# A change to a kernel

A Trainium2 kernel in Tile. Each change is traced through the code before it is run; then its result is given, and at the end why.

## The inputs

From the reference program:

~~~python
D_MODEL = 1024
BATCH = 1
SEQ = 256
DEPTH = 2
D_PLE = 256
D_POOL = 512
D_CONV = D_MODEL - D_POOL
POOL_WINDOWS = (2, 4, 8, 16)
N_POOL_GROUPS = len(POOL_WINDOWS)
POOL_GROUP_DIM = D_POOL // N_POOL_GROUPS
CONV_WIDTH = 31
D_IN_PROJ = D_POOL + 2 * D_CONV
D_FF_DENSE = 2816
N_EXPERTS = 8
TOP_K = 2
D_FF_EXPERT = 3584
N_DENSE = (DEPTH + 1) // 2
N_MOE = DEPTH // 2
DEEPNORM_ALPHA = (2.0 * DEPTH) ** 0.25
DEEPNORM_BETA = (8.0 * DEPTH) ** -0.25
LN_EPS = 1e-5
kernel_name = "hybrid_pool_conformer_moe_deepnorm"
_drawn_inputs = setup_inputs
def setup_inputs(seed: int = 0) -> dict:
    key = jax.random.key(seed)
    ks = iter(jax.random.split(key, 32))
    f32 = jnp.float32
    def nrm(shape, scale):
        return jax.random.normal(next(ks), shape, f32) * scale
    def gain(shape):
        return 1.0 + nrm(shape, 0.02)
    L = DEPTH
    return {
        "x": nrm((BATCH, SEQ, D_MODEL), 1.0),
        "p": nrm((DEPTH, BATCH, SEQ, D_PLE), 1.0),
        "w_in": nrm((L, D_MODEL, D_IN_PROJ), D_MODEL ** -0.5),
        "pool_w": nrm((L, N_POOL_GROUPS, POOL_GROUP_DIM, POOL_GROUP_DIM), POOL_GROUP_DIM ** -0.5),
        "pool_scale": gain((L, D_POOL)),
        "conv_w": nrm((L, CONV_WIDTH, D_CONV), CONV_WIDTH ** -0.5),
        "conv_b": nrm((L, D_CONV), 0.02),
        "conv_ln_g": gain((L, D_CONV)),
        "conv_ln_b": nrm((L, D_CONV), 0.02),
        "conv_pw": nrm((L, D_CONV, D_CONV), D_CONV ** -0.5),
        "w_out": nrm((L, D_MODEL, D_MODEL), DEEPNORM_BETA * D_MODEL ** -0.5),
        "ln1_g": gain((L, D_MODEL)),
        "ln1_b": nrm((L, D_MODEL), 0.02),
        "dense_w1": nrm((N_DENSE, D_MODEL, D_FF_DENSE), D_MODEL ** -0.5),
        "dense_w3": nrm((N_DENSE, D_MODEL, D_FF_DENSE), D_MODEL ** -0.5),
        "dense_w2": nrm((N_DENSE, D_FF_DENSE, D_MODEL), DEEPNORM_BETA * D_FF_DENSE ** -0.5),
        "router_w": nrm((N_MOE, D_MODEL, N_EXPERTS), D_MODEL ** -0.5),
        "exp_w1": nrm((N_MOE, N_EXPERTS, D_MODEL, D_FF_EXPERT), D_MODEL ** -0.5),
        "exp_w3": nrm((N_MOE, N_EXPERTS, D_MODEL, D_FF_EXPERT), D_MODEL ** -0.5),
        "exp_w2": nrm((N_MOE, N_EXPERTS, D_FF_EXPERT, D_MODEL), DEEPNORM_BETA * D_FF_EXPERT ** -0.5),
        "ln2_g": gain((L, D_MODEL)),
        "ln2_b": nrm((L, D_MODEL), 0.02),
        "ple_gate_w": nrm((L, D_MODEL, D_MODEL), D_MODEL ** -0.5),
        "ple_w": nrm((L, D_PLE, D_MODEL), DEEPNORM_BETA * D_PLE ** -0.5),
    }
def setup_inputs(seed=0):
    import zlib
    import numpy as np
    out = dict(_drawn_inputs(seed))
    spreads = {}
    factors = {'pool_scale': 7.327, 'conv_b': 5.899, 'conv_ln_g': 7.109, 'conv_ln_b': 8.0}
    for name, (base, spread) in spreads.items():
        noise = np.random.default_rng([zlib.crc32(name.encode()), seed]).standard_normal(out[name].shape)
        drawn = base * np.exp(spread * noise) if base else spread * noise
        out[name] = __import__('jax').numpy.asarray(drawn.astype(out[name].dtype))
    for name, factor in factors.items():
        out[name] = (out[name] * factor).astype(out[name].dtype)
    return out
~~~

## The kernel

This version passes the check below. Parts that the changes do not touch are left out, as marked.

~~~python
from contextlib import ExitStack
import numpy as np
import concourse.bass as bass
import concourse.tile as tile
from concourse import mybir
from concourse._compat import with_exitstack
F32 = mybir.dt.float32
F32R = mybir.dt.float32r
I32 = mybir.dt.int32
AF = mybir.ActivationFunctionType
ALU = mybir.AluOpType
AX = mybir.AxisListType
PSUM = bass.MemoryType.PSUM
P = 128
D = 1024
S = 256
L = 2
KD = D // P
NPOOL = 512
NCONV = 512
TAPS = 31
NG = 4
POOL_WINDOWS = (2, 4, 8, 16)
DFF = 2816
DFE = 3584
NE = 8
FE = DFE // 512
ALPHA = (2.0 * L) ** 0.25
EPS = 1e-5
DENSE_CHUNKS = [(c * 512, min(512, DFF - c * 512)) for c in range((DFF + 511) // 512)]
ND = len(DENSE_CHUNKS)
SLOTS = 14
HL_PRE, HL_MOE = 10, 5
DIRECT = ("plw", "wo0", "pw", "ple")
DT = 20
V_CW, V_CB, V_PS = 0, 124, 128
NV = 132
C_ID, C_LT, C_ONE, C_IOTA, C_TIE = 0, 128, 256, 384, 512
NC_ = C_TIE + 64
class Weights:
    def __init__(self, nc, pool):
        self.nc, self.pool = nc, pool
        self.items, self.loads, self.names = [], [], {}
        self.loaded = self.made = 0
        self.hl, self.cap = HL_PRE, 0
    def add(self, name, src, k, n):
        direct = name[:-1] in DIRECT
        m = k if direct else 1024 // n
        for j in range(0, k, m):
            self.names.setdefault(name, []).append(len(self.items))
            self.items.append(dict(load=len(self.loads), at=j * n, k=m, n=n, direct=direct, done=False))
        self.loads.append((src, k * n))
    def slot(self, n, dt=F32):
        return self.pool.tile([P, 2048], dt, tag="w", name="w")[:, :n]
    def load(self, upto, pieces=1):
        while self.loaded < min(upto, len(self.loads)):
            src, n = self.loads[self.loaded]
            t = self.slot(n)
            for i in range(pieces):
                s = slice(i * n // pieces, (i + 1) * n // pieces)
                self.nc.sync.dma_start(t[:, s], src[:, s])
            self.loads[self.loaded] = t
            self.loaded += 1
    def live(self, direct):
        return sum(1 for it in self.items[:self.made] if it["direct"] == direct and not it["done"])
    def advance(self, least, rest=None):
        nc = self.nc
        rest = rest or nc.vector
        while self.made < len(self.items):
            it = self.items[self.made]
            if self.made > least and (self.made >= self.cap or not it["direct"] and self.live(False) >= self.hl):
                break
            assert it["direct"] or self.live(False) < self.hl
            self.load(it["load"] + 1)
            k, n, w = it["k"], it["n"], self.loads[it["load"]]
            w = w[:, it["at"]:it["at"] + k * n]
            v = lambda t: t.rearrange("p (k n) -> p k n", k=k)
            if it["direct"]:
                it["F"] = v(w)
            else:
                t = self.slot(2048, F32R)
                h, l = t[:, :k * n], t[:, 1024:1024 + k * n]
                nc.scalar.copy(h, w)
                rest.tensor_tensor(l, w, h.bitcast(F32), op=ALU.subtract)
                it["H"], it["L"] = v(h), v(l)
            self.made += 1
        nxt = self.items[self.made]["load"] if self.made < len(self.items) else len(self.loads)
        self.load(nxt + SLOTS - self.hl - self.live(True))
    def prepare(self, name, parts=None, rest=None):
        ids = self.names[name]
        self.advance(ids[len(ids) - 1 if parts is None else parts - 1], rest)
    def get(self, i):
        self.advance(i)
        return self.items[i]
    def one(self, name):
        return self.names[name][0], self.get(self.names[name][0])["F"]
    def done(self, i):
        self.items[i]["done"] = True
class Split:
    def __init__(self, h, l, f=None):
        self.h, self.l, self.f = h, l, f
    def __getitem__(self, key):
        return Split(*(None if t is None else t[key] for t in (self.h, self.l, self.f)))
@with_exitstack
def trunk(ctx: ExitStack, tc: tile.TileContext, a: dict, out: bass.AP):
    nc = tc.nc
    cp = ctx.enter_context(tc.tile_pool(name="cp", bufs=1))
    wp = ctx.enter_context(tc.tile_pool(name="wp", bufs=SLOTS))
    ap = ctx.enter_context(tc.tile_pool(name="ap", bufs=1))
    sm = ctx.enter_context(tc.tile_pool(name="sm", bufs=2))
    pacc = ctx.enter_context(tc.tile_pool(name="pacc", bufs=4, space=PSUM))
    pmm = ctx.enter_context(tc.tile_pool(name="pmm", bufs=4, space=PSUM))
    def acc(name):
        return pacc.tile([P, 512], F32, tag="acc", name=name)
    def mmt(name):
        return pmm.tile([P, 512], F32, tag="mm", name=name)
    def tl(tag, shape, dt=F32):
        return ap.tile([P] + shape, dt, tag=tag, name=tag)
    W = Weights(nc, wp)
    for l in range(L):
        for b in range(2):
            W.add(f"wg{b}{l}", a["w_gv"][l, 0, b], KD, 256)
            W.add(f"wv{b}{l}", a["w_gv"][l, 1, b], KD, 256)
        for k in range(2):
            W.add(f"wu{l}", a["w_u"][l, :, k * 2048:(k + 1) * 2048], 4, 512)
        W.add(f"plw{l}", a["w_small"][l, :, 2048:2560], 4, P)
        for c in range(2):
            W.add(f"wo0{l}", a["w_out"][l, c, :, 0:2048], 4, 512)
        for c in range(2):
            W.add(f"ple{l}", a["ple_w"][l, c], 2, 512)
        W.add(f"pw{l}", a["w_small"][l, :, 0:2048], 4, 512)
        for c in range(2):
            W.add(f"wo1{l}", a["w_out"][l, c, :, 2048:4096], 4, 512)
        def up_items(tag, w1, w3, nf):
            for t, src in (("w1", w1), ("w3", w3)):
                for b in range(0, KD * nf, 2048):
                    W.add(f"{t}{tag}", src[:, b:b + 2048], 2048 // nf, nf)
        def down_items(tag, w2, nf):
            for b in range(0, nf // P * D, 2048):
                W.add(f"w2{tag}", w2[:, b:b + 2048], 2, D)
        if l % 2 == 0:
            units = [(f"d{c}", a["dense_w1"][c], a["dense_w3"][c], a["dense_w2"][c], nf)
                     for c, (f0, nf) in enumerate(DENSE_CHUNKS)]
        else:
            units = [(f"e{e}_{c}", a["exp_w1"][e, c], a["exp_w3"][e, c], a["exp_w2"][e, c], 512)
                     for e in range(NE) for c in range(FE)]
        for i, (tag, w1, w3, w2, nf) in enumerate(units):
            up_items(tag, w1, w3, nf)
            if i:
                down_items(units[i - 1][0], units[i - 1][3], units[i - 1][4])
        down_items(units[-1][0], units[-1][3], units[-1][4])
        for c in range(2):
            for b in range(2):
                W.add(f"gate{c}{l}", a["ple_gate_w"][l, c, :, b * 2048:(b + 1) * 2048], 4, 512)
    def half(t, h):
        return t[:, :, h * P:(h + 1) * P]
    xF = tl("xF", [2, KD, P])
    nc.sync.dma_start(xF[:, 0], a["xT"][0])
    W.load(1, 2)
    nc.sync.dma_start(xF[:, 1], a["xT"][1])
    W.load(2, 2)
    con = cp.tile([P, NC_], F32, name="con")
    nc.sync.dma_start(con, a["con"])
    vec = cp.tile([P, L, NV], F32, name="vec")
    nc.sync.dma_start(vec, a["vec"])
    W.load(6)
    xr = [tl(f"xr{h}", [D]) for h in range(2)]
    ident = con[:, C_ID:C_ID + P]
    ltri = con[:, C_LT:C_LT + P]
    ones = con[:, C_ONE:C_ONE + P]
    iota = con[:, C_IOTA:C_IOTA + P]
    tie = con[:, C_TIE:C_TIE + 64].rearrange("p (e f) -> p e f", e=NE)
    neghalf = cp.tile([P, 1], F32, name="neghalf")
    nc.vector.memset(neghalf, -0.5)
    dummy = cp.tile([P, 1], F32, name="dummy")
    def table(func):
        nc.scalar.activation(dummy, neghalf, func)
    def split_into(dst, src):
        nc.scalar.copy(dst.h, src)
        nc.vector.tensor_sub(dst.l, src, dst.h.bitcast(F32))
        if dst.f is not None:
            nc.scalar.copy(dst.f, src)
    def new_xT(f=None):
        return [Split(tl(f"xH{h}", [KD, P], F32R), tl(f"xL{h}", [KD, P], F32R), None if f is None else f[:, h])
                for h in range(2)]
    def bank(t, n):
        return t[:, :n * P].rearrange("p (i t) -> p i t", i=n)
    def transposes(src, n):
        t = mmt("tr")
        for i in range(n):
            nc.tensor.transpose(t[:, i * P:(i + 1) * P], src[:, i * P:(i + 1) * P], ident)
        return bank(t, n)
    def to_xT(dst, src, c):
        split_into(dst[:, 4 * c:4 * c + 4, :], transposes(src[:, c * 512:(c + 1) * 512], 4))
    def mm(ps, x, it, cols, start, stop):
        if it["direct"]:
            nc.tensor.matmul(ps, x.f, it["F"][cols], start=start, stop=stop)
        else:
            wh, wl = it["H"][cols], it["L"][cols]
            nc.tensor.matmul(ps, x.h, wh, start=start, stop=False)
            nc.tensor.matmul(ps, x.h, wl, start=False, stop=False)
            nc.tensor.matmul(ps, x.l, wh, start=False, stop=stop)
    ALL = slice(None)
    def proj(ids, ps, x, k0=0, first=True, last=True, free=False):
        at = k0
        for n, i in enumerate(ids):
            it = W.get(i)
            for j in range(it["k"]):
                mm(ps[:, :it["n"]], x[:, at, :], it, (ALL, j), first and n == 0 and j == 0,
                   last and n == len(ids) - 1 and j == it["k"] - 1)
                at += 1
            if free:
                W.done(i)
    def both(name, pss, xs):
        ids = W.names[name]
        at = 0
        for n, i in enumerate(ids):
            for ps, x in zip(pss, xs):
                proj([i], ps, x, at, n == 0, n == len(ids) - 1, x is xs[-1])
            at += W.items[i]["k"]
    def norm_scalars(srcs):
        st = sm.tile([P, 2, 6], F32, tag="st", name="st")
        for i, s_ in enumerate(srcs):
            nc.vector.bn_stats(st[:, i], s_)
        mv = sm.tile([P, 2], F32, tag="mv", name="mv")
        nc.vector.bn_aggr(mv, st[:, :len(srcs)].rearrange("p a b -> p (a b)"))
        ve = sm.tile([P, 1], F32, tag="ve", name="ve")
        nc.vector.tensor_scalar_add(ve, mv[:, 1:2], EPS)
        rs = sm.tile([P, 1], F32, tag="rs", name="rs")
        nc.gpsimd.tensor_tensor(rs, ve, neghalf, op=ALU.pow)
        return mv[:, 0:1], rs
    def gains(l, name, n, tag, q=nc.gpsimd):
        r = []
        for s in "gb":
            t = tl(f"{tag}{s}", [n])
            q.dma_start(t, a[f"{name}_{s}"][l:l + 1, :].to_broadcast([P, n]))
            r.append(t)
        return r
    def norm_begin(x, psums):
        cs = [x[:, c * 512:(c + 1) * 512] for c in range(2)]
        if psums is not None:
            for c in range(2):
                nc.vector.scalar_tensor_tensor(cs[c], cs[c], ALPHA, psums[c], op0=ALU.mult, op1=ALU.add)
        return norm_scalars(cs)
    def norm_apply(gb, x, scalars, c):
        cs = slice(c * 512, (c + 1) * 512)
        mu, rs = scalars
        nc.vector.scalar_tensor_tensor(x[:, cs], x[:, cs], mu, gb[0][:, cs], op0=ALU.subtract, op1=ALU.mult)
        nc.vector.scalar_tensor_tensor(x[:, cs], x[:, cs], rs, gb[1][:, cs], op0=ALU.mult, op1=ALU.add)
    def norm(gb, x, psums):
        sc = norm_begin(x, psums)
        for c in range(2):
            norm_apply(gb, x, sc, c)
    def embedding(l, ple, pT, c, h):
        i = W.names[f"ple{l}"][c]
        w = W.get(i)["F"]
        ps = mmt("ps_ple")
        for k in range(2):
            nc.tensor.matmul(ps, pT[:, k, h * P:(h + 1) * P], w[:, k, :], start=k == 0, stop=k == 1)
        if h:
            W.done(i)
        return lambda: nc.scalar.copy(ple[h][:, c * 512:(c + 1) * 512], ps)
    def mixer(l, xT, xr, late):
# ... lines 264 to 274 left out
        pT = tl("pT", [2, S])
# ... lines 276 to 301 left out
        def taps(b, lo=0, hi=DT):
            n = TAPS - DT
            for t in range(lo, hi):
                for i in range(2):
                    tap(b, i, t)
                for u_ in range(t * n // DT, (t + 1) * n // DT):
                    for i in range(2):
                        tap(b, i, DT + u_)
            if hi == DT:
                for i in range(2):
                    nc.vector.tensor_add(yc[:, 2 * b + i], yc[:, 2 * b + i], part[b][:, i])
        def gate(b, h):
            pg = acc("ps_g")
            proj(W.names[f"wg{b}{l}"], pg, xT[h], free=h == 1)
            nc.scalar.activation(vb[b][h], pg[:, :256], AF.Sigmoid)
        def value(b, h):
            pv = acc("ps_v")
            proj(W.names[f"wv{b}{l}"], pv, xT[h], free=h == 1)
            return lambda: nc.vector.tensor_mul(vb[b][h], pv[:, :256], vb[b][h])
        def turn(b, h):
            nc.scalar.copy(vT[b][:, :, 32 + h * P:32 + (h + 1) * P], transposes(vb[b][h], 2))
# ... lines 323 to 343 left out
        ps = [acc("ps_u") for h in range(2)]
# ... lines 345 to 355 left out
        for g in range(NG):
            m = mw[g // 2][:, g % 2]
            ps = mmt("ps_d")
            nc.tensor.matmul(ps[:, :S], u[0][:, g * P:(g + 1) * P], m[:, 0:S], start=True, stop=False)
            nc.tensor.matmul(ps[:, P:S], u[1][:, g * P:(g + 1) * P], m[:, S:S + P], start=False, stop=True)
            nc.scalar.copy(catP[:, g, :], ps[:, :S])
        taps(1, 4, 8)
        for g in range(NG):
            ps = mmt("ps_y")
            nc.tensor.matmul(ps[:, :S], plw[:, g, :], catP[:, g, :], start=True, stop=True)
            nc.scalar.activation(catP[:, g, :], ps[:, :S], AF.Copy, scale=vec[:, l, V_PS + g:V_PS + g + 1])
        W.done(i)
        taps(1, 8)
        gb = gains(l, "ln1", D, "n")
        W.prepare(f"wo1{l}")
        mix = [[acc("ps_o") for c in range(2)] for h in range(2)]
        for c in range(2):
            i = W.names[f"wo0{l}"][c]
            for h in range(2):
                proj([i], mix[h][c], Split(None, None, half(catP, h)), last=False)
            W.done(i)
        ple = [tl(f"ple{h}", [D]) for h in range(2)]
        ts = []
        for h in range(2):
            t = mmt("ps_t")
            for ct in range(4):
                nc.tensor.transpose(t[:, ct * P:(ct + 1) * P], yc[:, ct, h * P:(h + 1) * P], ident)
            ts.append(t)
        catC = [Split(tl(f"gH{h}", [4, P], F32R), tl(f"gL{h}", [4, P], F32R)) for h in range(2)]
        sT, copies = [], []
        for h in range(2):
            copies.append(embedding(l, ple, pT, 0, h))
            mu, rs = norm_scalars([ts[h]])
            nc.vector.scalar_tensor_tensor(v[h], ts[h], mu, cgb[0], op0=ALU.subtract, op1=ALU.mult)
            nc.vector.scalar_tensor_tensor(v[h], v[h], rs, cgb[1], op0=ALU.mult, op1=ALU.add)
            nc.scalar.activation(v[h], v[h], AF.Silu)
            sT.append(tl(f"g{h}", [4, P]))
            nc.scalar.copy(sT[h], transposes(v[h], 4))
        ipw, pw = W.one(f"pw{l}")
        for f in copies:
            f()
        for h in range(2):
            ps = mmt("ps_pw")
            for m in range(4):
                for k in range(4):
                    nc.tensor.matmul(ps[:, m * P:(m + 1) * P], pw[:, k, m * P:(m + 1) * P], sT[h][:, k],
                                     start=k == 0, stop=k == 3)
            split_into(catC[h], bank(ps, 4))
        W.done(ipw)
        if l % 2 == 0:
            W.prepare("w1d0")
        def project(h):
            for c in range(2):
                proj(W.names[f"wo1{l}"][2 * c:2 * c + 2], mix[h][c], catC[h], first=False, free=h == 1)
        return gb, mix, project, ple, pT
    def silu(p1, nf, h):
        s_ = tl(f"s{h}", [512])
        nc.scalar.activation(s_[:, :nf], p1[:, :nf], AF.Silu)
        return s_
    def glu(s_, p3, nf, h, gate=None):
        g = tl(f"g{h}", [512])
        if gate is None:
            nc.vector.tensor_mul(g[:, :nf], p3[:, :nf], s_[:, :nf])
        else:
            nc.vector.scalar_tensor_tensor(g[:, :nf], p3[:, :nf], gate, s_[:, :nf], op0=ALU.mult, op1=ALU.mult)
        return g
    def hidden(g, nf, h):
        n = nf // P
        gT = Split(tl(f"gH{h}", [4, P], F32R), tl(f"gL{h}", [4, P], F32R))
        split_into(gT[:, :n, :], transposes(g, n))
        return gT
    def down(ids, accs, gT, first, last, free):
        for n, i in enumerate(ids):
            it = W.get(i)
            for c in range(2):
                mm(accs[c], gT[:, n, :], it, (ALL, 0, slice(c * 512, (c + 1) * 512)),
                   first and n == 0, last and n == len(ids) - 1)
            if free:
                W.done(i)
    def dense(l, xr, gb1, mix, project, ple, pT):
        xT = new_xT()
        project(0)
# ... lines 438 to 442 left out
        sc = norm_begin(xr[1], mix[1])
        copies = [embedding(l, ple, pT, 1, h) for h in range(2)]
        gs, prev = [None] * 2, [None] * 2
# ... lines 446 to 462 left out
        gb = gains(l, "ln2", D, "n")
        accs = [[acc("f") for _ in range(2)] for _ in range(2)]
        W.cap = W.names["w2d%d" % (ND - 1)][-1] + 1
# ... lines 466 to 481 left out
        gT = [None] * 2
# ... lines 483 to 491 left out
        xT2 = new_xT()
        for c in range(2):
            to_xT(xT2[0], xr[0], c)
        sc = norm_begin(xr[1], accs[1])
        for c in range(2):
            norm_apply(gb, xr[1], sc, c)
        def late():
            for c in range(2):
                to_xT(xT2[1], xr[1], c)
        return xT2, late
    def select(e, posm, gate, base, par):
        sel = tl(f"m{par}", [2, P])
        cc = tl(f"cc{par}", [2, 2])
        for h in range(2):
            nc.vector.tensor_scalar_add(cc[:, h, 0:1], posm[:, h, bass.ds(e, 1)], -float(base))
            nc.vector.tensor_copy(cc[:, h, 1:2], gate[:, h, bass.ds(e, 1)])
            nc.vector.tensor_scalar(sel[:, h], iota, cc[:, h, 0:1], None, op0=ALU.is_equal)
        ps = mmt("ps_sel")
        for h in range(2):
            nc.tensor.transpose(ps[:, h * P:(h + 1) * P], sel[:, h], ident)
        selT = tl(f"m{2 + par}", [2, P], F32R)
        nc.scalar.copy(selT, bank(ps, 2))
        ps = mmt("ps_gsl")
        for h in range(2):
            nc.tensor.matmul(ps[:, 0:1], sel[:, h], cc[:, h, 1:2], start=h == 0, stop=h == 1)
        gsl = tl(f"gsl{par}", [1])
        nc.vector.tensor_copy(gsl, ps[:, 0:1])
        return sel, selT, gsl
    def gather(sel, xr, par, blocks=(0, 1), xg=None):
        xg = xg or Split(tl(f"xH{par}", [KD, P], F32R), tl(f"xL{par}", [KD, P], F32R))
        for b in blocks:
            t = mmt("ps_xg")
            for i in range(4):
                k = b * 4 + i
                for h in range(2):
                    nc.tensor.matmul(t[:, i * P:(i + 1) * P], xr[h][:, k * P:(k + 1) * P], sel[:, h],
                                     start=h == 0, stop=h == 1)
            split_into(xg[:, b * 4:b * 4 + 4, :], bank(t, 4))
        return xg
    def evacuate(accs):
        y = Split(tl("cat", [2, 512], F32R), tl("yc", [2, 512], F32R))
        for c in range(2):
            split_into(y[:, c, :], accs[c])
        return y
    def scatter(selT, y, yacc):
        for h in range(2):
            for c in range(2):
                ps = mmt("ps_sc")
                nc.tensor.matmul(ps, selT[:, h], y.h[:, c], start=True, stop=False)
                nc.tensor.matmul(ps, selT[:, h], y.l[:, c], start=False, stop=True)
                yo = yacc[h][:, c * 512:(c + 1) * 512]
                nc.vector.tensor_add(yo, yo, ps)
    def extra(e, posm, gate, xr, yacc):
        sel, selT, gsl = select(e, posm, gate, P, 1)
        xg = gather(sel, xr, 1)
        accs = [acc("y") for _ in range(2)]
        def item(name, c, b, k):
            w = tl("yc", [1024])
            nc.sync.dma_start(w, a[name][bass.ds(e, 1), c, :, b * 1024:(b + 1) * 1024].rearrange("o p f -> (o p) f"))
            s = Split(tl("cat", [1024], F32R), tl("cg", [1024], F32R))
            split_into(s, w)
            v = lambda t: t.rearrange("p (k n) -> p k n", k=k)
            return dict(direct=False, H=v(s.h), L=v(s.l))
        for c in range(FE):
            pp = []
            for name in ("exp_w1", "exp_w3"):
                ps = mmt("po")
                for b in range(4):
                    it = item(name, c, b, 2)
                    for j in range(2):
                        k = b * 2 + j
                        mm(ps, xg[:, k, :], it, (ALL, j), k == 0, k == KD - 1)
                pp.append(ps)
            gT = hidden(glu(silu(pp[0], 512, 1), pp[1], 512, 1, gsl), 512, 1)
            for b in range(4):
                it = item("exp_w2", c, b, 1)
                for n in range(2):
                    mm(accs[n], gT[:, b, :], it, (ALL, 0, slice(n * 512, (n + 1) * 512)),
                       c == 0 and b == 0, c == FE - 1 and b == 3)
        scatter(selT, evacuate(accs), yacc)
    def moe(l, xr, gb1, mix, project, ple, pT):
        xT = new_xT()
        project(0)
        norm(gb1, xr[0], mix[0])
        project(1)
        for c in range(2):
            to_xT(xT[0], xr[0], c)
        W.hl = HL_MOE
        norm(gb1, xr[1], mix[1])
        wr = tl("wr", [KD, NE])
        nc.gpsimd.dma_start(wr, a["router"])
        wrs = tl("wrs", [KD, 2, NE], F32R)
        split_into(Split(wrs[:, :, 0], wrs[:, :, 1]), wr)
        lg = tl("lg", [2, NE])
        msk = tl("msk", [2, NE])
        gate = tl("gate", [2, NE])
        posm = tl("posm", [2, NE])
        for h in range(2):
            if h:
                for f in [embedding(l, ple, pT, 1, j) for j in range(2)]:
                    f()
                for c in range(2):
                    to_xT(xT[1], xr[1], c)
            ps = mmt("ps_r")
            for k in range(KD):
                xh, xl = xT[h].h[:, k, :], xT[h].l[:, k, :]
                if k:
                    nc.tensor.matmul(ps[:, :NE], xl, wrs[:, k, 0], start=False, stop=False)
                nc.tensor.matmul(ps[:, :2 * NE], xh, wrs[:, k].rearrange("p a e -> p (a e)"),
                                 start=k == 0, stop=k == KD - 1)
                if not k:
                    nc.tensor.matmul(ps[:, :NE], xl, wrs[:, k, 0], start=False, stop=False)
            nc.vector.tensor_copy(lg[:, h], ps[:, NE:2 * NE])
            nc.vector.tensor_add(lg[:, h], lg[:, h], ps[:, :NE])
            lh = lg[:, h]
            rows = lh[:, :, None].to_broadcast([P, NE, NE])
            cols = lh[:, None, :].to_broadcast([P, NE, NE])
            gt = sm.tile([P, NE, NE], F32, tag="gt", name="gt")
            eq = sm.tile([P, NE, NE], F32, tag="eq", name="eq")
            nc.vector.tensor_tensor(gt, cols, rows, op=ALU.is_gt)
            nc.vector.tensor_tensor(eq, cols, rows, op=ALU.is_equal)
            nc.vector.tensor_mul(eq, eq, tie)
            nc.vector.tensor_add(gt, gt, eq)
            rank = sm.tile([P, NE], F32, tag="rank", name="rank")
            nc.vector.tensor_reduce(rank, gt, axis=AX.X, op=ALU.add)
            nc.vector.tensor_scalar(msk[:, h], rank, 2.0, None, op0=ALU.is_lt)
            mx = sm.tile([P, 8], F32, tag="mx", name="mx")
            nc.vector.max(mx, lh)
            df = sm.tile([P, 2], F32, tag="df", name="df")
            nc.vector.tensor_sub(df[:, 0:1], mx[:, 0:1], mx[:, 1:2])
            nc.vector.tensor_sub(df[:, 1:2], mx[:, 1:2], mx[:, 0:1])
            gp = sm.tile([P, 2], F32, tag="gp", name="gp")
            nc.scalar.activation(gp, df, AF.Sigmoid)
            o1 = sm.tile([P, NE], F32, tag="o1", name="o1")
            nc.vector.tensor_scalar(o1, rank, 0.0, gp[:, 0:1], op0=ALU.is_equal, op1=ALU.mult)
            nc.vector.tensor_scalar(gate[:, h], rank, 1.0, gp[:, 1:2], op0=ALU.is_equal, op1=ALU.mult)
            nc.vector.tensor_add(gate[:, h], gate[:, h], o1)
        ps = mmt("ps_pos")
        nc.tensor.matmul(ps[:, 0:NE], ltri, msk[:, 0], start=True, stop=True)
        nc.tensor.matmul(ps[:, NE:2 * NE], ones, msk[:, 0], start=True, stop=False, skip_group_check=True)
        nc.tensor.matmul(ps[:, NE:2 * NE], ltri, msk[:, 1], start=False, stop=True, skip_group_check=True)
        nc.tensor.matmul(ps[:, 2 * NE:3 * NE], ones, msk[:, 0], start=True, stop=False, skip_group_check=True)
        nc.tensor.matmul(ps[:, 2 * NE:3 * NE], ones, msk[:, 1], start=False, stop=True, skip_group_check=True)
        off = sm.tile([P, 2, NE], F32, tag="off", name="off")
        nc.vector.tensor_scalar(off, msk, -512.0, 512.0, op0=ALU.mult, op1=ALU.add)
        nc.vector.tensor_add(posm.rearrange("p h e -> p (h e)"), off.rearrange("p h e -> p (h e)"), ps[:, 0:2 * NE])
        cmax = sm.tile([P, 1], F32, tag="cmax", name="cmax")
        nc.vector.tensor_reduce(cmax, ps[:, 2 * NE:3 * NE], axis=AX.X, op=ALU.max)
        ci = sm.tile([P, 1], I32, tag="ci", name="ci")
        nc.vector.tensor_copy(ci, cmax)
        yacc2 = tl("xF", [2, D])
        yacc = [yacc2[:, h] for h in range(2)]
        for h in range(2):
            nc.vector.tensor_scalar_mul(yacc[h], xr[h], ALPHA)
        gb = gains(l, "ln2", D, "n")
        W.cap = W.names[f"gate1{l}"][-1] + 1
        more = lambda: over(ci, posm, gate, xr, yacc)
        experts(posm, gate, xr, yacc, more)
        W.hl = HL_PRE
        xT2 = new_xT()
        sc = [norm_begin(yacc[h], None) for h in range(1)]
        for c in range(2):
            norm_apply(gb, yacc[0], sc[0], c)
            to_xT(xT2[0], yacc[0], c)
        norm(gb, yacc[1], None)
        def late():
            for c in range(2):
                to_xT(xT2[1], yacc[1], c)
        return xT2, yacc, late
    def over(ci, posm, gate, xr, yacc):
        cnt = nc.values_load(ci[0:1, 0:1], min_val=0, max_val=S)
        with tc.If(cnt > P):
            with tc.For_i(0, NE, 1) as e:
                extra(e, posm, gate, xr, yacc)
    def experts(posm, gate, xr, yacc, more):
        def begin(e):
            return select(e, posm, gate, 0, e % 2)
        nxt = begin(0)
        nxt = nxt[1:] + (gather(nxt[0], xr, 0),)
        prev = pend = None
        for e in range(NE):
            selT, gsl, xg = nxt
            accs = [acc("y") for _ in range(2)]
            for c in range(FE):
                par = c % 2
                p1 = mmt("p1")
                both(f"w1e{e}_{c}", [p1], [xg])
                s_ = silu(p1, 512, par)
                if e + 1 < NE:
                    if c == 2:
                        sel, selT1, gsl1 = begin(e + 1)
                    if c == 3:
                        xg1 = gather(sel, xr, (e + 1) % 2, (0,))
                    if c == 4:
                        gather(sel, xr, (e + 1) % 2, (1,), xg1)
                        nxt = selT1, gsl1, xg1
                p3 = mmt("p3")
                both(f"w3e{e}_{c}", [p3], [xg])
                g = glu(s_, p3, 512, par, gsl)
                if prev is not None:
                    pe, pc, paccs, pgT, pselT = prev
                    ids = W.names[f"w2e{pe}_{pc}"]
                    down(ids, paccs, pgT, pc == 0, pc == FE - 1, True)
                    if pc == FE - 1:
                        pend = pselT, evacuate(paccs)
                prev = e, c, accs, hidden(g, 512, par), selT
                if e == 0 and c == 0:
                    more()
                if pend is not None and c == 1:
                    scatter(*pend, yacc)
                    pend = None
        pe, pc, paccs, pgT, pselT = prev
        down(W.names[f"w2e{pe}_{pc}"], paccs, pgT, False, True, True)
        scatter(pselT, evacuate(paccs), yacc)
    def embed_gate(l, xT, late, xr, ple, last):
        xTn = None if last else new_xT()
        def combine(h, c, ps):
            cs = slice(c * 512, (c + 1) * 512)
            sg = tl(f"s{h}", [512])
            nc.scalar.activation(sg, ps, AF.Sigmoid)
            nc.vector.tensor_mul(sg, sg, ple[h][:, cs])
            nc.vector.tensor_add(xr[h][:, cs], sg, xr[h][:, cs])
            if last:
                nc.sync.dma_start(out[h * P:(h + 1) * P, cs], xr[h][:, cs])
        for c in range(2):
            ids = W.names[f"gate{c}{l}"]
            for h in range(2):
                ps = acc("ps_gate")
                proj(ids[:2], ps, xT[h], last=False, free=h == 1)
                if c == 0 and h == 0:
                    late()
                    W.prepare(f"gate1{l}")
                if c == 1 and not last:
                    to_xT(xTn[h], xr[h], 0)
                proj(ids[2:], ps, xT[h], 4, first=False, free=h == 1)
                combine(h, c, ps)
            if c == 0 and not last:
                W.prepare(f"wv0{l + 1}")
        if not last:
            to_xT(xTn[0], xr[0], 1)
        return xTn, lambda: to_xT(xTn[1], xr[1], 1)
    table(AF.Sigmoid)
    xT = new_xT()
    for h in range(2):
        split_into(xT[h], xF[:, h])
        W.prepare("wg00" if h == 0 else "wv00")
    late = lambda: None
    for l in range(L):
        xr1 = xr
# ... lines 741 to 745 left out
        xT, late = embed_gate(l, xT, late, xr, r[3], l == L - 1)
# ... lines 747 to 761 left out
def cols(w, n):
    K, N = w.shape
    return np.ascontiguousarray(w.reshape(K // P, P, N // n, n).transpose(2, 1, 0, 3)).reshape(N // n, P, (K // P) * n)
def rows(w, r):
    K, N = w.shape
    return np.ascontiguousarray(w.reshape(K // r, r // P, P, N).transpose(0, 2, 1, 3)).reshape(K // r, P, (r // P) * N)
def part(v):
    v = v.reshape(*v.shape[:-1], v.shape[-1] // P, P)
    return np.moveaxis(v, -1, 0)
# ... lines 771 to 788 left out
        for at, name in ((V_CB, "conv_b"), (V_PS, "pool_scale")):
# ... lines 790 to 808 left out
def kernel(**inputs):
# ... lines 810 to 813 left out
    for name, v in layout(inputs).items():
        v = np.ascontiguousarray(v)
        arrays[f"in_{name}"] = v
        aps[name] = nc.dram_tensor(f"in_{name}", v.shape, mybir.dt.from_np(v.dtype), kind="ExternalInput").ap()
    out = nc.dram_tensor("out_0", (S, D), F32, kind="ExternalOutput").ap()
# ... lines 819 to 823 left out
~~~

## The check

Each version is built for the chip and then run in the instruction-level simulator with its race detector on. The run must end, and the outputs must be finite and agree with the reference within bounds. A version can fail by a data race, a semaphore race, a deadlock, NaN or inf, wrong values, a read of memory that it has not written, or a refusal by the build. The simulator fills memory that was never written with NaN and refuses most reads of bytes that still belong to an earlier tile. Tile gives a tile its slot at its first write; tiles of one tag take their slots in the order in which the code first writes them, while other ready work may be reordered; a deadlock over slots is found when the kernel is built.

## Change 1, to the kernel above

~~~diff
--- before.py
+++ after.py
@@ -33,6 +33,7 @@
 HL_PRE, HL_MOE = 10, 5
 DIRECT = ("plw", "wo0", "pw", "ple")
 DT = 20
+MOE_POOL = (("w3", 3),)
 V_CW, V_CB, V_PS = 0, 124, 128
 NV = 132
 C_ID, C_LT, C_ONE, C_IOTA, C_TIE = 0, 128, 256, 384, 512
@@ -43,6 +44,7 @@
         self.items, self.loads, self.names = [], [], {}
         self.loaded = self.made = 0
         self.hl, self.cap = HL_PRE, 0
+        self.slow = set()
     def add(self, name, src, k, n):
         direct = name[:-1] in DIRECT
         m = k if direct else 1024 // n
@@ -65,7 +67,6 @@
         return sum(1 for it in self.items[:self.made] if it["direct"] == direct and not it["done"])
     def advance(self, least, rest=None):
         nc = self.nc
-        rest = rest or nc.vector
         while self.made < len(self.items):
             it = self.items[self.made]
             if self.made > least and (self.made >= self.cap or not it["direct"] and self.live(False) >= self.hl):
@@ -81,7 +82,8 @@
                 t = self.slot(2048, F32R)
                 h, l = t[:, :k * n], t[:, 1024:1024 + k * n]
                 nc.scalar.copy(h, w)
-                rest.tensor_tensor(l, w, h.bitcast(F32), op=ALU.subtract)
+                engine = rest or (nc.gpsimd if self.made in self.slow else nc.vector)
+                engine.tensor_tensor(l, w, h.bitcast(F32), op=ALU.subtract)
                 it["H"], it["L"] = v(h), v(l)
             self.made += 1
         nxt = self.items[self.made]["load"] if self.made < len(self.items) else len(self.loads)
@@ -108,10 +110,14 @@
     wp = ctx.enter_context(tc.tile_pool(name="wp", bufs=SLOTS))
     ap = ctx.enter_context(tc.tile_pool(name="ap", bufs=1))
     sm = ctx.enter_context(tc.tile_pool(name="sm", bufs=2))
-    pacc = ctx.enter_context(tc.tile_pool(name="pacc", bufs=4, space=PSUM))
+    pacc = ctx.enter_context(tc.tile_pool(name="pacc", bufs=1, space=PSUM))
     pmm = ctx.enter_context(tc.tile_pool(name="pmm", bufs=4, space=PSUM))
-    def acc(name):
-        return pacc.tile([P, 512], F32, tag="acc", name=name)
+    at = [0]
+    def acc(name, k=None):
+        if k is None:
+            k = at[0] % 4
+            at[0] += 1
+        return pacc.tile([P, 512], F32, tag=f"acc{k}", name=name)
     def mmt(name):
         return pmm.tile([P, 512], F32, tag="mm", name=name)
     def tl(tag, shape, dt=F32):
@@ -170,6 +176,8 @@
     ones = con[:, C_ONE:C_ONE + P]
     iota = con[:, C_IOTA:C_IOTA + P]
     tie = con[:, C_TIE:C_TIE + 64].rearrange("p (e f) -> p e f", e=NE)
+    wr = cp.tile([P, KD, NE], F32, name="wr")
+    nc.gpsimd.dma_start(wr, a["router"])
     neghalf = cp.tile([P, 1], F32, name="neghalf")
     nc.vector.memset(neghalf, -0.5)
     dummy = cp.tile([P, 1], F32, name="dummy")
@@ -391,6 +399,8 @@
             nc.scalar.activation(v[h], v[h], AF.Silu)
             sT.append(tl(f"g{h}", [4, P]))
             nc.scalar.copy(sT[h], transposes(v[h], 4))
+        if l % 2:
+            W.prepare("w1e0_0")
         ipw, pw = W.one(f"pw{l}")
         for f in copies:
             f()
@@ -533,10 +543,10 @@
         for c in range(2):
             split_into(y[:, c, :], accs[c])
         return y
-    def scatter(selT, y, yacc):
+    def scatter(selT, y, yacc, k):
         for h in range(2):
             for c in range(2):
-                ps = mmt("ps_sc")
+                ps = acc("ps_sc", k + h) if c else mmt("ps_sc")
                 nc.tensor.matmul(ps, selT[:, h], y.h[:, c], start=True, stop=False)
                 nc.tensor.matmul(ps, selT[:, h], y.l[:, c], start=False, stop=True)
                 yo = yacc[h][:, c * 512:(c + 1) * 512]
@@ -544,7 +554,7 @@
     def extra(e, posm, gate, xr, yacc):
         sel, selT, gsl = select(e, posm, gate, P, 1)
         xg = gather(sel, xr, 1)
-        accs = [acc("y") for _ in range(2)]
+        accs = [acc("y", 2 + c) for c in range(2)]
         def item(name, c, b, k):
             w = tl("yc", [1024])
             nc.sync.dma_start(w, a[name][bass.ds(e, 1), c, :, b * 1024:(b + 1) * 1024].rearrange("o p f -> (o p) f"))
@@ -568,30 +578,27 @@
                 for n in range(2):
                     mm(accs[n], gT[:, b, :], it, (ALL, 0, slice(n * 512, (n + 1) * 512)),
                        c == 0 and b == 0, c == FE - 1 and b == 3)
-        scatter(selT, evacuate(accs), yacc)
+        scatter(selT, evacuate(accs), yacc, 2)
     def moe(l, xr, gb1, mix, project, ple, pT):
         xT = new_xT()
+        wrs = tl("wrs", [KD, 2, NE], F32R)
+        split_into(Split(wrs[:, :, 0], wrs[:, :, 1]), wr)
         project(0)
         norm(gb1, xr[0], mix[0])
         project(1)
+        copies = [embedding(l, ple, pT, 1, 0)]
         for c in range(2):
             to_xT(xT[0], xr[0], c)
-        W.hl = HL_MOE
         norm(gb1, xr[1], mix[1])
-        wr = tl("wr", [KD, NE])
-        nc.gpsimd.dma_start(wr, a["router"])
-        wrs = tl("wrs", [KD, 2, NE], F32R)
-        split_into(Split(wrs[:, :, 0], wrs[:, :, 1]), wr)
+        W.prepare("w3e0_0", None, nc.gpsimd)
+        table(AF.Sigmoid)
+        p1, p3 = ([acc(n) for _ in range(2)] for n in ("p1", "p3"))
+        proj(W.names["w1e0_0"], p1[0], xT[0])
+        copies.append(embedding(l, ple, pT, 1, 1))
+        for c in range(2):
+            to_xT(xT[1], xr[1], c)
         lg = tl("lg", [2, NE])
-        msk = tl("msk", [2, NE])
-        gate = tl("gate", [2, NE])
-        posm = tl("posm", [2, NE])
-        for h in range(2):
-            if h:
-                for f in [embedding(l, ple, pT, 1, j) for j in range(2)]:
-                    f()
-                for c in range(2):
-                    to_xT(xT[1], xr[1], c)
+        for h in range(2):
             ps = mmt("ps_r")
             for k in range(KD):
                 xh, xl = xT[h].h[:, k, :], xT[h].l[:, k, :]
@@ -603,29 +610,77 @@
                     nc.tensor.matmul(ps[:, :NE], xl, wrs[:, k, 0], start=False, stop=False)
             nc.vector.tensor_copy(lg[:, h], ps[:, NE:2 * NE])
             nc.vector.tensor_add(lg[:, h], lg[:, h], ps[:, :NE])
-            lh = lg[:, h]
-            rows = lh[:, :, None].to_broadcast([P, NE, NE])
-            cols = lh[:, None, :].to_broadcast([P, NE, NE])
-            gt = sm.tile([P, NE, NE], F32, tag="gt", name="gt")
-            eq = sm.tile([P, NE, NE], F32, tag="eq", name="eq")
-            nc.vector.tensor_tensor(gt, cols, rows, op=ALU.is_gt)
-            nc.vector.tensor_tensor(eq, cols, rows, op=ALU.is_equal)
-            nc.vector.tensor_mul(eq, eq, tie)
-            nc.vector.tensor_add(gt, gt, eq)
-            rank = sm.tile([P, NE], F32, tag="rank", name="rank")
-            nc.vector.tensor_reduce(rank, gt, axis=AX.X, op=ALU.add)
-            nc.vector.tensor_scalar(msk[:, h], rank, 2.0, None, op0=ALU.is_lt)
-            mx = sm.tile([P, 8], F32, tag="mx", name="mx")
-            nc.vector.max(mx, lh)
-            df = sm.tile([P, 2], F32, tag="df", name="df")
-            nc.vector.tensor_sub(df[:, 0:1], mx[:, 0:1], mx[:, 1:2])
-            nc.vector.tensor_sub(df[:, 1:2], mx[:, 1:2], mx[:, 0:1])
-            gp = sm.tile([P, 2], F32, tag="gp", name="gp")
-            nc.scalar.activation(gp, df, AF.Sigmoid)
-            o1 = sm.tile([P, NE], F32, tag="o1", name="o1")
-            nc.vector.tensor_scalar(o1, rank, 0.0, gp[:, 0:1], op0=ALU.is_equal, op1=ALU.mult)
-            nc.vector.tensor_scalar(gate[:, h], rank, 1.0, gp[:, 1:2], op0=ALU.is_equal, op1=ALU.mult)
-            nc.vector.tensor_add(gate[:, h], gate[:, h], o1)
+        proj(W.names["w1e0_0"], p1[1], xT[1], free=True)
+        gate, posm, more = route(lg, xr)
+        W.cap = W.names[f"gate1{l}"][-1] + 1
+        proj(W.names["w3e0_0"], p3[0], xT[0])
+        ss = [silu(p1[h], 512, h) for h in range(2)]
+        for f in copies:
+            f()
+        sel, selT, gsl = select(0, posm, gate, 0, 0)
+        xg = gather(sel, xr, 0)
+        gs = [glu(ss[0], p3[0], 512, 0, gate[:, 0, 0:1])]
+        proj(W.names["w3e0_0"], p3[1], xT[1], free=True)
+        gs.append(glu(ss[1], p3[1], 512, 1, gate[:, 1, 0:1]))
+        W.hl = HL_MOE
+        W.slow = {W.names[f"{w}e{e}_{c}"][j] for e in range(NE) for c in range(FE) for w, j in MOE_POOL}
+        yacc2 = tl("xF", [2, D])
+        yacc = [yacc2[:, h] for h in range(2)]
+        for h in range(2):
+            nc.gpsimd.tensor_scalar_mul(yacc[h], xr[h], ALPHA)
+        gb = gains(l, "ln2", D, "n")
+        def first():
+            t = mmt("tr")
+            for i in range(4):
+                for h in range(2):
+                    nc.tensor.matmul(t[:, i * P:(i + 1) * P], gs[h][:, i * P:(i + 1) * P], sel[:, h],
+                                     start=h == 0, stop=h == 1)
+            gT = Split(tl("gH0", [4, P], F32R), tl("gL0", [4, P], F32R))
+            split_into(gT, bank(t, 4))
+            return gT
+        experts(posm, gate, xr, yacc, (selT, gsl, xg), first, lambda: more(yacc))
+        W.hl = HL_PRE
+        xT2 = new_xT()
+        sc = [norm_begin(yacc[h], None) for h in range(1)]
+        for c in range(2):
+            norm_apply(gb, yacc[0], sc[0], c)
+            to_xT(xT2[0], yacc[0], c)
+        norm(gb, yacc[1], None)
+        def late():
+            for c in range(2):
+                to_xT(xT2[1], yacc[1], c)
+        return xT2, yacc, late
+    def route(lg, xr):
+        msk = tl("msk", [2, NE])
+        gate = tl("gate", [2, NE])
+        posm = tl("posm", [2, NE])
+        gt = tl("gt", [2, NE, NE])
+        eq = tl("eq", [2, NE, NE])
+        rank = tl("rank", [2, NE])
+        mx = tl("mx", [2, 8])
+        df = tl("df", [2, 2])
+        gp = tl("gp", [2, 2])
+        o1 = tl("o1", [2, NE])
+        for h in range(2):
+            nc.vector.max(mx[:, h], lg[:, h])
+        nc.vector.tensor_sub(df[:, :, 0], mx[:, :, 0], mx[:, :, 1])
+        nc.vector.tensor_sub(df[:, :, 1], mx[:, :, 1], mx[:, :, 0])
+        nc.scalar.activation(gp, df, AF.Sigmoid)
+        table(AF.Silu)
+        shape = [P, 2, NE, NE]
+        rows = lg[:, :, :, None].to_broadcast(shape)
+        cols = lg[:, :, None, :].to_broadcast(shape)
+        nc.vector.tensor_tensor(gt, cols, rows, op=ALU.is_gt)
+        nc.vector.tensor_tensor(eq, cols, rows, op=ALU.is_equal)
+        for h in range(2):
+            nc.vector.tensor_mul(eq[:, h], eq[:, h], tie)
+        nc.vector.tensor_add(gt, gt, eq)
+        nc.vector.tensor_reduce(rank, gt, axis=AX.X, op=ALU.add)
+        nc.vector.tensor_scalar(msk, rank, 2.0, None, op0=ALU.is_lt)
+        for h in range(2):
+            nc.vector.tensor_scalar(o1[:, h], rank[:, h], 0.0, gp[:, h, 0:1], op0=ALU.is_equal, op1=ALU.mult)
+            nc.vector.tensor_scalar(gate[:, h], rank[:, h], 1.0, gp[:, h, 1:2], op0=ALU.is_equal, op1=ALU.mult)
+        nc.vector.tensor_add(gate, gate, o1)
         ps = mmt("ps_pos")
         nc.tensor.matmul(ps[:, 0:NE], ltri, msk[:, 0], start=True, stop=True)
         nc.tensor.matmul(ps[:, NE:2 * NE], ones, msk[:, 0], start=True, stop=False, skip_group_check=True)
@@ -639,52 +694,33 @@
         nc.vector.tensor_reduce(cmax, ps[:, 2 * NE:3 * NE], axis=AX.X, op=ALU.max)
         ci = sm.tile([P, 1], I32, tag="ci", name="ci")
         nc.vector.tensor_copy(ci, cmax)
-        yacc2 = tl("xF", [2, D])
-        yacc = [yacc2[:, h] for h in range(2)]
-        for h in range(2):
-            nc.vector.tensor_scalar_mul(yacc[h], xr[h], ALPHA)
-        gb = gains(l, "ln2", D, "n")
-        W.cap = W.names[f"gate1{l}"][-1] + 1
-        more = lambda: over(ci, posm, gate, xr, yacc)
-        experts(posm, gate, xr, yacc, more)
-        W.hl = HL_PRE
-        xT2 = new_xT()
-        sc = [norm_begin(yacc[h], None) for h in range(1)]
-        for c in range(2):
-            norm_apply(gb, yacc[0], sc[0], c)
-            to_xT(xT2[0], yacc[0], c)
-        norm(gb, yacc[1], None)
-        def late():
-            for c in range(2):
-                to_xT(xT2[1], yacc[1], c)
-        return xT2, yacc, late
+        return gate, posm, lambda yacc: over(ci, posm, gate, xr, yacc)
     def over(ci, posm, gate, xr, yacc):
         cnt = nc.values_load(ci[0:1, 0:1], min_val=0, max_val=S)
         with tc.If(cnt > P):
             with tc.For_i(0, NE, 1) as e:
                 extra(e, posm, gate, xr, yacc)
-    def experts(posm, gate, xr, yacc, more):
-        def begin(e):
-            return select(e, posm, gate, 0, e % 2)
-        nxt = begin(0)
-        nxt = nxt[1:] + (gather(nxt[0], xr, 0),)
+    def experts(posm, gate, xr, yacc, nxt, first, more):
         prev = pend = None
         for e in range(NE):
             selT, gsl, xg = nxt
-            accs = [acc("y") for _ in range(2)]
+            accs = [acc("y", 2 * (e % 2) + c) for c in range(2)]
             for c in range(FE):
                 par = c % 2
+                if e == 0 and c == 0:
+                    continue
                 p1 = mmt("p1")
                 both(f"w1e{e}_{c}", [p1], [xg])
+                if e == 0 and c == 1:
+                    prev = 0, 0, accs, first(), selT
                 s_ = silu(p1, 512, par)
                 if e + 1 < NE:
-                    if c == 2:
-                        sel, selT1, gsl1 = begin(e + 1)
                     if c == 3:
+                        sel, *nxt = select(e + 1, posm, gate, 0, (e + 1) % 2)
+                    if c == 4:
                         xg1 = gather(sel, xr, (e + 1) % 2, (0,))
-                    if c == 4:
-                        gather(sel, xr, (e + 1) % 2, (1,), xg1)
-                        nxt = selT1, gsl1, xg1
+                    if c == 5:
+                        nxt.append(gather(sel, xr, (e + 1) % 2, (1,), xg1))
                 p3 = mmt("p3")
                 both(f"w3e{e}_{c}", [p3], [xg])
                 g = glu(s_, p3, 512, par, gsl)
@@ -693,16 +729,16 @@
                     ids = W.names[f"w2e{pe}_{pc}"]
                     down(ids, paccs, pgT, pc == 0, pc == FE - 1, True)
                     if pc == FE - 1:
-                        pend = pselT, evacuate(paccs)
+                        pend = pselT, evacuate(paccs), 2 * (pe % 2)
                 prev = e, c, accs, hidden(g, 512, par), selT
-                if e == 0 and c == 0:
+                if e == 0 and c == 2:
                     more()
                 if pend is not None and c == 1:
-                    scatter(*pend, yacc)
+                    scatter(*pend[:2], yacc, pend[2])
                     pend = None
         pe, pc, paccs, pgT, pselT = prev
         down(W.names[f"w2e{pe}_{pc}"], paccs, pgT, False, True, True)
-        scatter(pselT, evacuate(paccs), yacc)
+        scatter(pselT, evacuate(paccs), yacc, 2 * (pe % 2))
     def embed_gate(l, xT, late, xr, ple, last):
         xTn = None if last else new_xT()
         def combine(h, c, ps):
~~~

### Trace

1. The diff, hunk by hunk.
- `MOE_POOL`, `self.slow`, `engine = rest or (...)`: a listed item's low part is subtracted on gpsimd, in tag `w`.
- `pacc`: bufs 4 under one tag becomes bufs 1 under tags acc0..acc3, with counter `at` or explicit `k`.
- `wr` moves to pool `cp`, loaded at the start.
- mixer: `W.prepare("w1e0_0")` for odd l, before `W.one`.
- `scatter` takes `k`; its c=1 half uses `acc(k + h)`. `extra` uses acc2 and acc3.
- `moe`: unit e0_0 runs on all 256 tokens (`p1`, `p3`, `ss`, `gs`), `HL_MOE` is set later, yacc scaling moves to gpsimd, and `first` gathers the product.
- `route`: both halves batched, tiles moved from `sm` to `ap`.
- `experts`: chunk (0,0) skipped, select/gather at c=3,4,5, `more()` at (0,2), acc tags by parity.

2. PSUM total: four acc tags of one bank plus four mm banks is 8 banks, the whole PSUM. It fits.

3. Acc tags in `moe`. `mix` is four consecutive acc tiles, so all four tags. `p1` and `p3` are the next four and again take each tag once. Their first write is `proj(W.names["w1e0_0"], p1[0], xT[0])`, after `norm(gb1, xr[0], mix[0])` and `norm(gb1, xr[1], mix[1])`, the last readers of mix. Do the e=0 accumulators clash? `acc("y", 0)` and `acc("y", 1)` are first written by `down` at (0,1), after silu and glu have read p1 and p3. Nothing those readers need comes later.

4. Acc tags in `experts`. e=0: acc0,1; e=1: acc2,3; e=7: acc2,3. At (1,0) e=0 is evacuated; at (1,1) `down` starts acc2,3, then `scatter` with k=0 uses acc0,1, already read. e=2 writes acc0,1 at (2,1), after that scatter. The last scatter has k=2 after its own evacuate. During `more()` at (0,2), acc0,1 hold open sums and `extra` touches acc2,3 only: separate banks, so neither a start flag nor a bank collision reaches them. Inside `extra`, `evacuate(accs)` reads acc2,3 before scatter rewrites them.

5. SBUF tags across `more()`. The new tiles of `extra` are in m1, m3, cc1, gsl1, xH1, xL1, s1, g1, gH1, gL1, yc, cat, cg; it also adds into yacc (xF). At (0,2) the live ones include m2, gsl0, xH0, xL0 and `prev`'s gH0, gL0 (par 0). Nothing live is taken.

6. Is `gather(sel, xr, 0)` too early, since it rewrites xH0 before the last w3 projection? p3[0] with xT[0] precedes it, and only p3[1] with xT[1] follows. xH0 is dead there.

7. Items and slots. A w1 or w3 of width 512 has two loads and four items (m = 1024//512 = 2), so `("w3", 3)` is a valid index. In the mixer wo1 gives 4 live split items and w1e0_0 four more: 8 < 10. Direct items pw and ple c=1 make 10 slots; the horizon adds 14-10-2 = 2 raws. At most 12 remain. After `project(1)` 4 are live; w3e0_0 makes 8, with the old cap stopping more.

8. After `W.cap` rises, the p3[0] projection makes items until 10 live: w3e0_0 4, w1e0_1 4, w3e0_1 2. The p3[1] pass frees four and makes three (w3e0_1[2], [3], w2e0_0[0]), leaving 9. Then `W.hl = HL_MOE` is 5. Does the assert `self.live(False) < self.hl` fire? All of w1e0_1 and w3e0_1 are made, so their gets break out of the loop. After w1e0_1, 5 are live; w3e0_1[0] done leaves 4, so the next get makes w2e0_0[1], and likewise [2], [3]. Every forced item finds fewer than 5. It holds.

9. The first get under hl=5 calls `self.load(nxt + 9)`: up to 9 raws beside 9 split items, 18 tiles for 14 slots. Is that a deadlock? The last four loads wait for releases. Those come from the w1e0_1 matmuls, which need made items, xH0 and a mm bank, and no new `w` tile. Four releases admit the loads: 9 raws, w3e0_1's 4 and w2e0_0[0] is 14. The next `w` write, w2e0_0[1], follows w3e0_1[0] being done. No cycle; the sync queue only stalls. Before the If, raws are at most 9 and split items at most 5, so no earlier load needs work behind the If.

10. mm banks: both `embedding` tiles wait for `for f in copies`, leaving two banks for transposes, ps_r and ps_pos. Each of those is read at once, and the ple copies need only their own matmuls and, in written order, earlier ScalarE work that does not read their banks. No wait loop.

11. Consumption order: items are added w1e0_1, w3e0_1, w2e0_0, and (0,1) uses p1, p3, then `down` of `prev = 0, 0, accs, first(), selT` with start at pc 0. `first` computes gs[h] transposed times sel[:, h] over h, giving [hidden, slot], the layout `hidden` gives. Its gate is `gate[:, h, 0:1]` per token, expert 0; overflow tokens have no column in sel and are handled by `extra` over all FE chunks. Is gs lost? g1 is rewritten by glu at (0,1), after `first()` has read it; sel (m0) is read before select(2).

12. `route`: gt is [P,2,8,8], gt[h,e,f] = lg[h,f] > lg[h,e], the old meaning. Three free dims suit the form of three 3-D patterns that the Trainium skill's scalar operand page names for the tensor-tensor layout; partitions are carried separately. The reduce gives [P,2,8]. The tie product is per half. df, gp and o1 are all written before reading. Bytes match the former two-buffer `sm` tiles, so growth is about nil.

13. Engines: gpsimd gets yacc scaling and subtractions, all operands in SBUF; the Trainium skill's GPSIMD page forbids only PSUM here. `wr` is written by its DMA before `split_into` reads it, and wrs before the router matmuls. `sel, *nxt = select(...)` leaves a two-element list, and the append makes the three that the next e unpacks.

14. Lines of mixer left out also draw round-robin acc tiles. A held `pv` is released by a multiply depending on pv and the sigmoid, not on a later acc tile. The unseen callers cannot be checked further.

15. No fault was met. The riskiest access is the over-committed `w` loads of step 9, closed by `both(f"w1e{e}_{c}", [p1], [xg])`, whose items are already made and are freed without new slots. Next is acc2,3 inside `extra`, closed by e=0 holding only acc0,1. The forecast is a pass.

Verdict before the run: it passes the check (chance of passing: 82 in 100).

### Result

The version passed the check.

## Why change 1 passed

A near version deadlocked:

~~~text
DeadlockException: Deadlock detected!
Tile y_3920 (needed by I-3865, BassTileConditionalBlock from kernel.py::696) is waiting for a slot of tag 'acc' of pool 'pacc' (bufs=4); only 2 of that tag's slots are held (by y_3575, y_3576), but this control-flow block can't start until as many are free as its body uses.
If the tiles on a line above must be live at the same time, raise bufs= for their tag or give some of them another tag.
  line 851, in kernel: with tile.TileContext(nc) as tc, tc.manual_schedule():
~~~

From that version to this one (the hunks that bear on the fault; one other is left out):

~~~diff
--- before.py
+++ after.py
@@ -111,8 +111,12 @@
     ap = ctx.enter_context(tc.tile_pool(name="ap", bufs=1))
     sm = ctx.enter_context(tc.tile_pool(name="sm", bufs=2))
-    pacc = ctx.enter_context(tc.tile_pool(name="pacc", bufs=4, space=PSUM))
+    pacc = ctx.enter_context(tc.tile_pool(name="pacc", bufs=1, space=PSUM))
     pmm = ctx.enter_context(tc.tile_pool(name="pmm", bufs=4, space=PSUM))
-    def acc(name):
-        return pacc.tile([P, 512], F32, tag="acc", name=name)
+    at = [0]
+    def acc(name, k=None):
+        if k is None:
+            k = at[0] % 4
+            at[0] += 1
+        return pacc.tile([P, 512], F32, tag=f"acc{k}", name=name)
     def mmt(name):
         return pmm.tile([P, 512], F32, tag="mm", name=name)
@@ -540,8 +544,8 @@
             split_into(y[:, c, :], accs[c])
         return y
-    def scatter(selT, y, yacc):
+    def scatter(selT, y, yacc, k):
         for h in range(2):
             for c in range(2):
-                ps = (acc if c else mmt)("ps_sc")
+                ps = acc("ps_sc", k + h) if c else mmt("ps_sc")
                 nc.tensor.matmul(ps, selT[:, h], y.h[:, c], start=True, stop=False)
                 nc.tensor.matmul(ps, selT[:, h], y.l[:, c], start=False, stop=True)
@@ -551,5 +555,5 @@
         sel, selT, gsl = select(e, posm, gate, P, 1)
         xg = gather(sel, xr, 1)
-        accs = [acc("y") for _ in range(2)]
+        accs = [acc("y", 2 + c) for c in range(2)]
         def item(name, c, b, k):
             w = tl("yc", [1024])
@@ -575,5 +579,5 @@
                     mm(accs[n], gT[:, b, :], it, (ALL, 0, slice(n * 512, (n + 1) * 512)),
                        c == 0 and b == 0, c == FE - 1 and b == 3)
-        scatter(selT, evacuate(accs), yacc)
+        scatter(selT, evacuate(accs), yacc, 2)
     def moe(l, xr, gb1, mix, project, ple, pT):
         xT = new_xT()
@@ -701,5 +705,5 @@
         for e in range(NE):
             selT, gsl, xg = nxt
-            accs = [acc("y") for _ in range(2)]
+            accs = [acc("y", 2 * (e % 2) + c) for c in range(2)]
             for c in range(FE):
                 par = c % 2
~~~

The easiest place to break is `more()`, moved from `c == 0` to `c == 2` of e=0. By then `down` has run for chunks 0 and 1, so both `accs` of e=0 hold open sums and keep their slots across the `tc.If`.

In the near version all of these tiles share tag `acc` with bufs=4. The body, `extra`, writes two `y` tiles and, through `(acc if c else mmt)("ps_sc")`, two more `acc` tiles. The message says y_3575 and y_3576 hold two slots, and the block cannot start until as many are free as its body uses. That leaves two. It does not print the body's count; the code names four `acc` tiles, so the extra demand likely comes from the two `ps_sc` tiles. The holders' sums end only after the block, so the wait never ends.

The rule, that a control-flow block needs its slots up front, comes from the message.

Here `acc("y", 2 * (e % 2) + c)` puts e=0 on acc0 and acc1. `acc("y", 2 + c)` and `scatter(selT, evacuate(accs), yacc, 2)` keep the body on acc2 and acc3, whose earlier tiles are already read. The body's scatter reuses the two tags it just evacuated. The base kernel, with `more()` at `c == 0`, ran the block before e=0's sums were first written, and its scatter used only `mmt`.

The trace in hindsight. Step 4 decided it: e=0 holds acc0 and acc1 while `extra` "touches acc2,3 only". The trace tested this as bank and data overlap, not as slots that a block must find free before it starts, so it closed the real risk without naming its rule. Step 15 put the `w` loads first and these banks second; the near run shows the second was the sharp one. Recounted and sound: 9 live split items before `HL_MOE` in step 8, and 18 tiles against 14 slots in step 9. Step 5's live list leaves out `posm`, `gate`, `xr` and `yacc`, which `extra` also uses, but no rewritten tag takes them. Step 14 rests on left-out lines. The pass settles step 9's wait, step 12's shapes and step 14's doubt for the checker only; the chip was not run.

To carry over. When a call holding a `tc.If` moves to a point where accumulators are open, count, for each tag with slots held there by tiles that the body does not use, those slots plus the ones the body uses, including its helpers, against bufs; give the held tiles and the body separate tags if they do not fit.
